# A change to a kernel

A Trainium2 kernel in Tile. Each change is traced through the code before it is run; then its result is given, and at the end why.

## The inputs

From the reference program:

~~~python
D_MODEL = 1024
BATCH = 1
SEQ = 256
DEPTH = 2
ROPE_THETA = 500000.0
Q_BLOCK = 128
NEG_INF = -1e30
NORM_EPS = 1e-6
POS_OFFSET_MAX = 512
HEAD_DIM = 64
PARTIAL_ROT = HEAD_DIM // 4
N_BRANCH = 4
BRANCH_W = 4 * HEAD_DIM
D_FF = 4 * D_MODEL
MLA_HEADS = 4
MLA_NOPE = 64
MLA_ROPE = 32
MLA_V = 64
MLA_Q_LORA = 256
MLA_KV_LORA = 128
NSA_HEADS = 4
NSA_CMP_LEN = 32
NSA_CMP_STRIDE = 16
NSA_SEL_LEN = 64
NSA_TOP_N = 8
NSA_WINDOW = 512
NSA_N_PATHS = 3
NSA_FORCED_SCORE = 1e4
FOX_HEADS = 4
DSA_HEADS = 4
IDX_HEADS = 8
IDX_DIM = 32
IDX_ROT = IDX_DIM // 4
DSA_TOP_K = 256
DSA_KEEP_DIV = 4
MLA_COLS = MLA_Q_LORA + MLA_KV_LORA + MLA_ROPE
NSA_COLS = NSA_HEADS * HEAD_DIM + 6 * HEAD_DIM + NSA_N_PATHS * NSA_HEADS
FOX_COLS = 3 * FOX_HEADS * HEAD_DIM + FOX_HEADS
DSA_COLS = DSA_HEADS * HEAD_DIM + 2 * HEAD_DIM + IDX_HEADS * IDX_DIM + IDX_DIM + IDX_HEADS
GATE_COLS = N_BRANCH * D_MODEL
IN_COLS = MLA_COLS + NSA_COLS + FOX_COLS + DSA_COLS + GATE_COLS
D_MIX = D_MODEL
def setup_inputs(seed=0):
    out = dict(first_inputs(seed))
    for name, value in second_inputs(seed + 1).items():
        if name != "x":
            out[name + "_2"] = value
    return out
def setup_inputs(seed=0):
    import zlib
    import numpy as np
    out = dict(_drawn_inputs(seed))
    spreads = {}
    factors = {'mla_q_norm_g': 8.0,
     'mla_kv_norm_g': 8.0,
     'fox_f_bias': 3.611,
     'b_a_2': 8.0,
     'conv_b_2': 5.669,
     'conv_ln_g_2': 8.0,
     'conv_ln_b_2': 8.0,
     'gla_norm_g_2': 8.0}
    for name, (base, spread) in spreads.items():
        noise = np.random.default_rng([zlib.crc32(name.encode()), seed]).standard_normal(out[name].shape)
        drawn = base * np.exp(spread * noise) if base else spread * noise
        out[name] = __import__('jax').numpy.asarray(drawn.astype(out[name].dtype))
    for name, factor in factors.items():
        out[name] = (out[name] * factor).astype(out[name].dtype)
    return out
~~~

## The kernel

This version passes the check below. Parts that the changes do not touch are left out, as marked.

~~~python
import math
from contextlib import ExitStack
import numpy as np
import concourse.bass as bass
import concourse.tile as tile
from concourse import mybir
from concourse._compat import with_exitstack
F32 = mybir.dt.float32
F32R = mybir.dt.float32r
BF16 = mybir.dt.bfloat16
I32 = mybir.dt.int32
U32 = mybir.dt.uint32
AF = mybir.ActivationFunctionType
ALU = mybir.AluOpType
AX = mybir.AxisListType
P = 128
T = 256
D = 1024
DEPTH = 2
THETA = 500000.0
NEG = -1e30
TAKEN = -1e38
NORM_EPS = 1e-6
LN_EPS = 1e-5
ALPHA = (2 * DEPTH) ** 0.25
Z_MLA, Z_NSA, Z_FOX, Z_DSA, Z_GATE = 0, 416, 1068, 1840, 2520
D_FF = 4096
D_FF2 = 2816
PROJ = 2576
def bc(ap, dim, n):
    return ap.unsqueeze(dim).to_broadcast(list(ap.shape[:dim]) + [n] + list(ap.shape[dim:]))
class Net:
    def __init__(self, ctx, tc, a, out):
        self.ctx, self.tc, self.nc, self.a, self.out = ctx, tc, tc.nc, a, out
        pool = lambda name, bufs: ctx.enter_context(tc.tile_pool(name=name, bufs=bufs))
        psum = lambda name, bufs: ctx.enter_context(
            tc.tile_pool(name=name, bufs=bufs, space=bass.MemoryType.PSUM))
# ... lines 38 to 40 left out
        self.small = pool("small", 4)
        self.pmm = psum("pmm", 3)
# ... lines 43 to 47 left out
        self.x = [self.act.tile([P, D], F32, name=f"x{t}") for t in range(2)]
    def unit(self, w, k0, nk, c0, cn, pieces=1, after=None):
        nc = self.nc
        if self.ready is not None:
            r, self.ready = self.ready, None
            return r
        raw = self.wp.tile([P, 4, 512], F32, name="raw", bufs=3)
        src = w.rearrange("(k p) n -> p k n", p=P)
        for i in range(0, nk, nk // pieces):
            j = i + nk // pieces
            nc.sync.dma_start(raw[:, i:j, :cn], src[:, k0 + i:k0 + j, c0:c0 + cn])
            if i == 0 and after is not None:
                after()
        hs, ls = [], []
        for k in range(0, nk, 2):
            for _ in range(min(self.bg_rate // 2, len(self.bg))):
                self.bg.pop(0)()
            m = min(2, nk - k)
            self.count += 1
            wp, sfx, nb = self.wp, "", 4
            if self.wp2 and self.count % 5 in [4]:
                wp, sfx, nb = self.wp2, "2", 1
            h = wp.tile([P, 2, 512], F32R, name="whi" + sfx, bufs=nb)
            lo = wp.tile([P, 2, 512], F32R, name="wlo" + sfx, bufs=nb)
            nc.scalar.copy(h[:, :m, :cn], raw[:, k:k + m, :cn])
            self.turn += 1
            eng = nc.gpsimd if self.share and self.share[self.turn % len(self.share)] else nc.vector
            eng.tensor_sub(lo[:, :m, :cn], raw[:, k:k + m, :cn], h[:, :m, :cn].bitcast(F32))
            for i in range(m):
                hs.append(h[:, i, :cn])
                ls.append(lo[:, i, :cn])
        return hs, ls
    def flush_bg(self):
        while self.bg:
            self.bg.pop(0)()
    def scratch_bank(self):
        return self.pS.tile([P, 2, T], F32, name="S").rearrange("p a b -> p (a b)")
    def linear(self, xT, K, w, cols, evac, kbase=0, mid=None, spare=False, bg_rate=None):
        nc = self.nc
        for c0, cn in cols:
            ps = [self.scratch_bank() if spare else self.pmm.tile([P, 512], F32, name="mm") for _ in range(2)]
            if mid is not None:
                share, self.share, self.turn = self.share, [1,0,1,1], 0
                us = [self.unit(w, k0, min(4, K - k0), c0, cn) for k0 in range(0, K, 4)]
                self.share = share
                for t in range(2):
                    if t == 1:
                        mid()
                        mid = None
                    for i, u in enumerate(us):
                        self.products(ps[t][:, :cn], xT, kbase + 4 * i, t, *u, i == 0, i == len(us) - 1)
                for t in range(2):
                    self.evacuate(evac, t, c0, cn, ps[t][:, :cn])
                continue
            for k0 in range(0, K, 4):
                nk = min(4, K - k0)
                hs, ls = self.unit(w, k0, nk, c0, cn)
                for t in range(2):
                    o = ps[t][:, :cn]
                    self.products(o, xT, kbase + k0, t, hs, ls, k0 == 0, k0 + nk == K)
                    self.bg_rate = self.bg_rate if bg_rate is None else bg_rate
                    if k0 + nk == K:
                        self.evacuate(evac, t, c0, cn, o)
    def wide_banks(self):
        return [[self.pmm.tile([P, 512], F32, name="mm") for _ in range(2)],
                [self.scratch_bank() for _ in range(2)]]
    def wide(self, xT, K, w, evac, done):
        ps = self.wide_banks()
        first = K % 4 or 4
        starts = [0] + list(range(first, K, 4))
        for k0 in starts[:-1]:
            nk = first if k0 == 0 else 4
            for n in range(2):
                u = self.unit(w, k0, nk, n * 512, 512)
                for t in range(2):
                    self.products(ps[n][t], xT, k0, t, *u, k0 == 0, False)
        self.wide_end(ps, xT, w, starts[-1], False, evac, done)
    def wide_end(self, ps, xT, w, k0, first, evac, done):
        share, self.share, self.turn = self.share, [0], 0
        us = [self.unit(w, k0, 4, n * 512, 512) for n in range(2)]
        for t in range(2):
            for n in range(2):
                self.products(ps[n][t], xT, k0, t, *us[n], first, True, self.early if t == 1 and n == 1 else None)
                evac(t, n * 512, 512, ps[n][t])
            done(t)
        self.share = share
    def products(self, o, xT, k0, t, hs, ls, first, last, within=None):
        nc, n = self.nc, len(hs)
        later, self.later = self.later, []
        for k in range(n):
            sh, sl = self.chunk(xT, k0 + k, t)
            nc.tensor.matmul(o, sh, hs[k], start=first and k == 0, stop=False)
            nc.tensor.matmul(o, sh, ls[k], start=False, stop=False)
            if k == 2 and within is not None:
                within()
            if k % 2 == 1 or k == n - 1:
                for j in range(k - k % 2, k + 1):
                    nc.tensor.matmul(o, self.chunk(xT, k0 + j, t)[1], hs[j], start=False, stop=last and j == n - 1)
        for f in later:
            f()
    def evacuate(self, evac, t, c0, cn, ps):
        f = evac(t, c0, cn, ps)
        if f is not None:
            self.later.append(f)
    def flush_later(self):
        later, self.later = self.later, []
        for f in later:
            f()
    def chunk(self, xT, k, t):
        if isinstance(xT, list):
            xT, k = xT[k // 2], k % 2
        return tuple(x[:, k, t * P:(t + 1) * P] for x in xT)
    def transposes(self, srcs, m=P):
        tp = self.ptp.tile([P, 4, P], F32, name="tp")
        for i, s in enumerate(srcs):
            self.nc.tensor.transpose(tp[:m, i, :], s, self.ident)
        return tp[:m, :len(srcs), :]
    def split_T(self, src, nk, dst, k0, t, scale=None):
        if isinstance(dst, list):
            assert nk % 2 == 0
            tp = self.transposes([src[:, k * P:(k + 1) * P] for k in range(nk)])
            for j in range(0, nk, 2):
                self.split(tp[:, j:j + 2], dst[(k0 + j) // 2], 0, 2, t, scale)
            return
        tp = self.transposes([src[:, k * P:(k + 1) * P] for k in range(nk)])
        return self.split(tp, dst, k0, nk, t, scale)
    def split(self, tp, dst, k0, nk, t, scale):
        nc = self.nc
        h = dst[0][:, k0:k0 + nk, t * P:(t + 1) * P]
        lo = dst[1][:, k0:k0 + nk, t * P:(t + 1) * P]
        if scale is None:
            a = nc.scalar.copy(h, tp)
            b = nc.vector.tensor_sub(lo, tp, h.bitcast(F32))
        else:
            a = nc.scalar.activation(h, tp, AF.Copy, scale=scale)
            b = nc.vector.scalar_tensor_tensor(lo, tp, scale, h.bitcast(F32), op0=ALU.mult, op1=ALU.subtract)
        return a, b
    def pair(self, pool, K, name, bufs=1):
        return (pool.tile([P, K, T], F32R, name=name + "h", bufs=bufs),
                pool.tile([P, K, T], F32R, name=name + "l", bufs=bufs))
    def bcast(self, src, n, name, bufs=1, pool=None, eng=None):
        g = (pool or self.act).tile([P, n], F32, name=name, bufs=bufs)
        (eng or self.nc.sync).dma_start(g, bass.AP(tensor=src.tensor, offset=src.offset, ap=[[0, P], [1, n]]))
        return g
    def rsqrt(self, ms, eps, n):
        nc = self.nc
        e = self.small.tile([P, n], F32, name=f"rse{n}")
        nc.vector.tensor_scalar(e, ms, eps, None, op0=ALU.add)
        r = self.small.tile([P, n], F32, name=f"rsq{n}", bufs=8)
        nc.gpsimd.tensor_tensor(r, e, self.mhalf[:, :n], op=ALU.pow)
        return r
    def recip(self, s, n, name="rcp"):
        r = self.small.tile([P, n], F32, name=f"{name}{n}", bufs=6)
        self.nc.vector.reciprocal(r, s)
        return r
    def constants(self):
        nc, c = self.nc, self.const
        self.ident = c.tile([P, P], F32, name="ident")
        ones = c.tile([P, 2, P], F32, name="ones")
        nc.vector.memset(ones, 1.0)
        self.ones = ones
        zeros = c.tile([P, T], F32, name="zeros")
        nc.vector.memset(zeros, 0.0)
        nc.gpsimd.affine_select(self.ident, ones[:, 0, :], [[-1, P]], ALU.is_equal, 0.0, base=0, channel_multiplier=1)
        self.ident_r = c.tile([P, P], F32R, name="ident_r")
        nc.scalar.copy(self.ident_r, self.ident)
        self.nident_r = c.tile([P, P], F32R, name="nident_r")
        nc.vector.tensor_scalar(self.nident_r, self.ident, NEG, None, op0=ALU.mult)
        mneg = c.tile([P, P], F32, name="mneg")
        nc.gpsimd.affine_select(mneg, zeros[:, :P], [[-1, P]], ALU.is_ge, NEG, base=0, channel_multiplier=1)
        self.mneg_r = c.tile([P, P], F32R, name="mneg_r")
        nc.vector.tensor_copy(self.mneg_r, mneg)
        self.mhalf = c.tile([P, 8], F32, name="mhalf")
        nc.gpsimd.memset(self.mhalf, -0.5)
        self.triones = c.tile([P, 2, P], F32, name="triones")
# ... lines 223 to 225 left out
    def block1_constants(self, pool):
        nc, c = self.nc, pool
        self.invalid = c.tile([P, 2, T], F32, name="invalid")
# ... lines 229 to 231 left out
        self.cmp_bias = c.tile([P, 2, 15], F32, name="cmp_bias")
        self.cmp_on = c.tile([P, 2, 15], F32, name="cmp_on")
# ... lines 234 to 237 left out
        hl = c.tile([8, 2], F32, name="hl")
# ... lines 239 to 241 left out
        sel = c.tile([8, 4], F32, name="sel")
        s2 = c.tile([8, 4], F32, name="sel2")
# ... lines 244 to 246 left out
        sp = c.tile([8, 4, 2], F32R, name="sel_p")
        sn = c.tile([8, 4, 2], F32R, name="sel_n")
# ... lines 249 to 252 left out
    def rope_tables(self, pool):
# ... lines 254 to 259 left out
        with self.tc.tile_pool(name="rope_tmp", bufs=1) as tp:
            inv = tp.tile([P, n], F32, name="inv")
            for i, v in enumerate(cols):
                nc.vector.memset(inv[:, i:i + 1], v)
            pi = tp.tile([P, 2], I32, name="pos_i")
            pos = self.a["positions"]
            nc.sync.dma_start(pi, bass.AP(tensor=pos.tensor, offset=pos.offset, ap=[[1, P], [P, 2]]))
            pf = tp.tile([P, 2], F32, name="pos_f")
            nc.vector.tensor_copy(pf, pi)
            ang = tp.tile([P, 2, n], F32, name="ang")
            nc.vector.tensor_tensor(ang, bc(pf, 2, n), bc(inv, 1, 2), op=ALU.mult)
            q = tp.tile([P, 2, n], F32, name="q")
# ... lines 272 to 282 left out
            sn = tp.tile([P, 2, n], F32, name="sn")
            nc.scalar.activation(sn, ang, AF.Sin)
            ab = tp.tile([P, 2, n], F32, name="ab")
            nc.vector.scalar_tensor_tensor(ab, ang, -1.0, ang, op0=ALU.mult, op1=ALU.max)
            nc.vector.tensor_scalar(ab, ab, -1.0, float(np.float32(math.pi / 2)), op0=ALU.mult, op1=ALU.add)
            cs = tp.tile([P, 2, n], F32, name="cs")
# ... lines 289 to 291 left out
            for rot in (32, 16, 8):
                h = rot // 2
                ct = pool.tile([P, 2, rot], F32, name=f"cos{rot}")
                st = pool.tile([P, 2, rot], F32, name=f"sin{rot}")
# ... lines 296 to 301 left out
    def apply_rope(self, view, rot, t, eng):
        nh = view.shape[1]
        h = rot // 2
        ct, st = self.rope[rot]
        u = self.small.tile([P, 9, 32], F32, name="rope_u", bufs=2)[:, :nh, :rot]
        eng.tensor_tensor(u[:, :, :h], view[:, :, h:rot], bc(st[:, t, :h], 1, nh), op=ALU.mult)
        eng.tensor_tensor(u[:, :, h:], view[:, :, :h], bc(st[:, t, h:], 1, nh), op=ALU.mult)
        eng.tensor_tensor(view[:, :, :rot], view[:, :, :rot], bc(ct[:, t, :], 1, nh), op=ALU.mult)
        eng.tensor_tensor(view[:, :, :rot], view[:, :, :rot], u, op=ALU.add)
    def prep_half(self, t, c, g, xT, ssq, square=True):
        nc = self.nc
        sl = slice(c * 512, (c + 1) * 512)
        xg = self.act.tile([P, 512], F32, name="xg", bufs=2)
        nc.vector.tensor_mul(xg, self.x[t][:, sl], g[:, sl])
        last = self.split_T(xg, 4, xT, c * 4, t)
        if square:
            self.square(t, c, ssq)
        return last
    def square(self, t, c, ssq):
        junk = self.act.tile([P, 512], BF16, name="junk", bufs=1)
        self.nc.scalar.activation(junk, self.x[t][:, c * 512:(c + 1) * 512], AF.Square, scale=1.0 / 32,
                                  accum_out=ssq[:, c:c + 1])
    def rms_stats(self, ssq, what):
        nc = self.nc
        s = self.small.tile([P, 1], F32, name="ms")
        nc.gpsimd.tensor_tensor(s, ssq[:, 0:1], ssq[:, 1:2], op=ALU.add)
        r = self.rsqrt(s, NORM_EPS, 1)
        if what == "half":
            h = self.small.tile([P, 1], F32, name="rhalf")
            nc.gpsimd.tensor_scalar(h, r, 0.5, None, op0=ALU.mult)
            return r, h
        if what == "square":
            h = self.small.tile([P, 1], F32, name="rsquare")
# ... lines 335 to 337 left out
    def new_xT(self):
        return self.pair(self.act, 8, "xT")
    def new_ssq(self):
        return [self.small.tile([P, 2], F32, name="ssq") for _ in range(2)]
    def block1(self):
        nc, a = self.nc, self.a
        xT, ssq = self.new_xT(), self.new_ssq()
        x = a["x"]
        g = self.act.tile([P, D], F32, name="gain", bufs=1)
        src = a["norm1_g"][0]
        def load(t, c):
            sl = slice(c * 512, (c + 1) * 512)
            nc.sync.dma_start(self.x[t][:, sl], x[0, t * P:(t + 1) * P, sl])
        def load_gain(c):
            nc.sync.dma_start(g[:, c * 512:(c + 1) * 512],
                              bass.AP(tensor=src.tensor, offset=src.offset + c * 512, ap=[[0, P], [1, 512]]))
        def second():
            load(0, 1)
            load_gain(1)
        load(0, 0)
        load_gain(0)
        last = self.prep_half(0, 0, g, xT, ssq[0], square=False)
        with self.tc.issue_after(last[1].ins):
            self.ready = self.unit(a["w_in"][0], 0, 4, 0, 504, pieces=2, after=second)
            last = self.prep_half(0, 1, g, xT, ssq[0], square=False)
        with self.tc.issue_after(last[0].ins), self.tc.issue_after(last[1].ins):
            for c in range(2):
                load(1, c)
# ... lines 366 to 369 left out
        with self.tc.tile_pool(name="b1const", bufs=1) as cpool:
            self.cpool = cpool
            for l in range(DEPTH):
                r = [self.rms_stats(ssq[t], "half") for t in range(2)]
                xT, ssq = self.attn_layer(l, xT, r)
                r2 = [self.rms_stats(ssq[t], "square")[1] for t in range(2)]
                if l < DEPTH - 1:
                    xT, ssq = self.ff_layer(l, xT, r2)
        self.mp = self.ctx.enter_context(self.tc.tile_pool(name="mem", bufs=1))
        self.block2_constants(self.mp)
        self.memory()
        return self.ff_layer(DEPTH - 1, xT, r2)[1]
    def memory(self):
        nc, a = self.nc, self.a
        self.memT = self.pair(self.mp, 8, "memT")
        for t in range(2):
            for c in range(2):
                m = self.act.tile([P, 512], F32, name="xg", bufs=2)
                nc.sync.dma_start(m, a["mem_2"][0, t * P:(t + 1) * P, c * 512:(c + 1) * 512])
                self.split_T(m, 4, self.memT, c * 4, t)
    def ff_layer(self, l, xT, r2):
        nc, a = self.nc, self.a
        last = l == DEPTH - 1
        with self.tc.tile_pool(name=f"ff{l}", bufs=1) as pool:
            hT = self.pair(pool, D_FF // P, "hT")
            def ev_up(t, c0, cn, ps):
                r = pool.tile([P, 512], F32, name="relu", bufs=2)
                nc.scalar.activation(r, ps, AF.Relu)
                nc.vector.tensor_mul(r, r, r)
                return lambda: self.split_T(r, 4, hT, c0 // P, t)
# ... lines 400 to 404 left out
            else:
                self.fg = [self.bcast(a["final_g"][c:c + 512], 512, "xg", 2) for c in (0, 512)]
                self.border = self.next_norm(a["ln0_g_2"], a["ln0_b_2"], lambda t, g, b: self.final_norm(t, ssq, g, b))
                self.xw = [self.mp.tile([P, D], F32, name=f"xw{t}") for t in range(2)]
                self.bnst = [self.small.tile([P, 2, 6], F32, name="bnst") for _ in range(2)]
            def ev_down(t, c0, cn, ps):
                xs = self.x[t][:, c0:c0 + cn]
                nc.vector.scalar_tensor_tensor(xs, ps, r2[t], xs, op0=ALU.mult, op1=ALU.add)
                if not last:
                    self.prep_half(t, c0 // 512, g, nxT, ssq[t])
                else:
                    junk = self.act.tile([P, 512], BF16, name="junk", bufs=1)
                    c = c0 // 512
                    nc.scalar.activation(junk, xs, AF.Square, scale=1.0 / 32, accum_out=ssq[t][:, c:c + 1])
                    if t == 0:
                        self.border_stats(t, c)
# ... lines 421 to 425 left out
    def attn_layer(self, l, xT, r):
        nc, a = self.nc, self.a
        w = a["w_in"][l]
        with self.tc.tile_pool(name=f"attn{l}", bufs=1) as pool:
            self.ap = pool
            z = [pool.tile([P, Z_GATE], F32, name=f"z{t}") for t in range(2)]
            def ev_z(t, c0, cn, ps):
                o = z[t][:, c0:c0 + cn]
                if t == 0:
                    nc.scalar.activation(o, ps, AF.Copy, scale=r[t][0])
                else:
                    nc.vector.tensor_scalar(o, ps, r[t][0], None, op0=ALU.mult)
# ... lines 438 to 440 left out
            def ev_gate(t, c0, cn, ps):
                o = pool.tile([P, 512], F32, name="th", bufs=8)
                nc.scalar.activation(o, ps, AF.Tanh, scale=r[t][1])
                th[t] = th.get(t, {})
                th[t][(c0 - Z_GATE) // 512] = o
# ... lines 446 to 461 left out
                def ev(t, c0, cn, ps):
                    c = c0 // 512
                    m = mixed[t][:, c0:c0 + cn]
                    q = th[t].pop(2 * n + c)
                    if n == 0:
                        nc.vector.scalar_tensor_tensor(m, q, 1.0, ps, op0=ALU.add, op1=ALU.mult)
                        return
                    nc.vector.scalar_tensor_tensor(q, q, 1.0, ps, op0=ALU.add, op1=ALU.mult)
                    (nc.vector if n == 3 else nc.gpsimd).tensor_tensor(m, m, q, op=ALU.add)
                    if n == 3:
                        self.split_T(m, 4, mT, c * 4, t, scale=0.5)
# ... lines 473 to 482 left out
            def ev_out(t, c0, cn, ps):
                xs = self.x[t][:, c0:c0 + cn]
                nc.vector.tensor_tensor(xs, ps, xs, op=ALU.add)
                self.prep_half(t, c0 // 512, g2, nxT, ssq[t])
            self.linear(mT, 8, a["w_out"][l], [(0, 512), (512, 512)], ev_out)
        return nxT, ssq
    def attend(self, t, S, O, V, gate=None, shared=False, first=True, last=True):
        nc, pool = self.nc, self.ap
        nk = (t + 1) * P
        nm = self.small.tile([P, 4], F32, name="nmax")
# ... lines 493 to 495 left out
        pe = pool.tile([P, 4, T], F32, name="pexp", bufs=2)
        sums = self.small.tile([P, 4], F32, name="sums")
# ... lines 498 to 504 left out
        for kt in range(t + 1):
            tp = self.transposes([pe[:, h, kt * P:(kt + 1) * P] for h in range(4)])
            pt = pool.tile([P, 4, P], F32, name="pT", bufs=2)
# ... lines 508 to 511 left out
            self.weighted(O, pt, lambda h: V(kt, h), shared, first and kt == 0, last and kt == t)
    def weighted(self, O, pt, V, shared, first, last):
        nc = self.nc
        for b in range(2):
            rows = slice(64 * b, 64 * b + 64)
            if shared:
                nc.tensor.matmul(O[rows, :, :], V(b), pt.rearrange("p (i b) q -> p i b q", b=2)[:, :, b, :],
                                 start=first, stop=last, skip_group_check=True)
            else:
                for i in range(2):
                    nc.tensor.matmul(O[rows, i, :], V(2 * i + b), pt[:, 2 * i + b, :], start=first and i == 0,
                                     stop=last and i == 1, skip_group_check=True)
    def new_O(self):
        return self.pO.tile([P, 4, P], F32, name="O")[:, :2, :]
    def scores(self, t, q, k, pre=None, mask=None):
        nc = self.nc
        nk = (t + 1) * P
        S = [self.pS.tile([P, 2, T], F32, name="S") for _ in range(2)]
# ... lines 530 to 542 left out
    def mla(self, l, z, oT):
# ... lines 544 to 547 left out
        for t in range(2):
            ms = self.small.tile([P, 2], F32, name="mla_ms")
            c = z[t][:, 0:384]
            junk = self.act.tile([P, 512], BF16, name="junk", bufs=1)
# ... lines 552 to 560 left out
        k = [pool.tile([P, 4, 96], F32, name=f"mla_k{t}") for t in range(2)]
        v = [pool.tile([P, 4, 64], F32, name=f"mla_v{t}") for t in range(2)]
        qT = pool.tile([P, 4, T], F32, name="qkT", bufs=2)[:96]
        kT = pool.tile([P, 4, T], F32, name="qkT", bufs=2)[:96]
        def ev_q(t, c0, cn, ps):
            nc.scalar.copy(q[t], ps.rearrange("p (h d) -> p h d", h=4))
            self.apply_rope(q[t][:, :, 64:96], 32, t, nc.vector)
            tp = self.transposes([q[t][:, h, :] for h in range(4)], 96)
            nc.scalar.activation(qT[:, :, t * P:(t + 1) * P], tp, AF.Copy, scale=96.0 ** -0.5)
        def ev_kv(t, c0, cn, ps):
            pv = ps.rearrange("p (h d) -> p h d", h=4)
            nc.gpsimd.tensor_copy(k[t][:, :, 64:96], bc(z[t][:, 384:416], 1, 4))
            nc.vector.tensor_copy(k[t][:, :, :64], pv[:, :, :64])
            nc.scalar.copy(v[t], pv[:, :, 64:])
            tp = self.transposes([k[t][:, h, :] for h in range(4)], 96)
            nc.vector.tensor_copy(kT[:, :, t * P:(t + 1) * P], tp)
        self.linear(cT, 2, a["mla_w_uq"][l], [(0, 384)], ev_q)
        self.linear(cT, 1, a["mla_w_ukv"][l], [(0, 512)], ev_kv, kbase=2)
        for t in range(2):
            S = self.scores(t, lambda h, t: qT[:, h, t * P:(t + 1) * P], lambda h, nk: kT[:, h, :nk])
            O = self.new_O()
            self.attend(t, S, O, lambda kt, h: v[kt][:, h, :])
            self.split(O, oT, 0, 2, t, None)
    def half(self, h):
        return slice((h % 2) * 64, (h % 2) * 64 + 64)
    def nsa(self, l, z, oT):
        nc, a, pool = self.nc, self.a, self.ap
        B = Z_NSA
        wk = self.wp.tile([P, 4, 512], F32, name="raw", bufs=3).rearrange("p a (m d) -> p (a m) d", d=64)
        wk = wk.rearrange("p (a m) d -> p a m d", a=2)
        nc.sync.dma_start(wk, a["nsa_cmp_w"][l].rearrange("a (m p) d -> p a m d", p=P))
        pe = pool.tile([32, P], F32, name="cmp_pe")
        nc.sync.dma_start(pe, a["nsa_cmp_pe"][l].rearrange("a (m j) d -> (a m) (j d)", j=2))
        qk = pool.tile([P, 4, T], F32, name="qkT", bufs=2)
        qT, kT = qk[:, 0:2], qk[:, 2:4]
        cT = pool.tile([P, 2, T], F32, name="cT")
        gw = [pool.tile([P, 12], F32, name=f"nsa_g{t}") for t in range(2)]
        for t in range(2):
# ... lines 599 to 601 left out
            dup = pool.tile([P, 4, P], F32, name="dup", bufs=1).rearrange("p a (b d) -> p a b d", b=2)
# ... lines 603 to 617 left out
        tp = self.ptp.tile([P, 4, P], F32, name="tp")
        nc.tensor.transpose(tp[:, 0, 0:32], pe, self.ident[0:32, 0:32])
        peT = pool.tile([P, 2, 16], F32, name="cmp_peT")
        nc.vector.tensor_copy(peT.rearrange("p a m -> p (a m)"), tp[:, 0, 0:32])
        blk = pool.tile([P, 2, 16, 15], F32, name="cmp_blk")
# ... lines 623 to 626 left out
        pc = self.ptp.tile([P, 4, P], F32, name="tp")
# ... lines 628 to 631 left out
        kc = pool.tile([P, 15], F32, name="kcmp")
        vc = pool.tile([15, 64], F32, name="vcmp")
# ... lines 634 to 637 left out
        def cmp_weights():
            S = [self.pS.tile([P, 2, T], F32, name="S") for _ in range(2)]
            s = pool.tile([P, 2, 4, 15], F32, name="cmp_s")
# ... lines 641 to 649 left out
            nm = self.small.tile([P, 8], F32, name="cmp_nm", bufs=2)
# ... lines 651 to 654 left out
            sm = self.small.tile([P, 8], F32, name="cmp_sum", bufs=2)
# ... lines 656 to 663 left out
        for t in range(2):
            O = self.new_O()
            tp = self.transposes([p_cmp[:, t, h, :] for h in range(4)], 15)
            pt = pool.tile([P, 4, P], F32, name="pT", bufs=2)[:15]
            nc.scalar.copy(pt, tp)
            self.weighted(O, pt, lambda h: vc, True, True, False)
            for i in range(2):
                S = self.scores(t, q, lambda h, nk: kT[self.half(h), i, :nk])
# ... lines 672 to 674 left out
    def fox(self, l, z, oT):
        nc, a, pool = self.nc, self.a, self.ap
        B = Z_FOX
        fb = self.bcast(a["fox_f_bias"][l], 4, "fox_b", 1, pool)
        y = pool.tile([P, 2, 4], F32, name="fox_y")
        for t in range(2):
            nc.gpsimd.tensor_tensor(y[:, t, :], z[t][:, B + 768:B + 772], fb, op=ALU.add)
        n = pool.tile([P, 2, 4], F32, name="fox_n")
# ... lines 683 to 687 left out
        lf = pool.tile([P, 2, 2, 4], F32, name="fox_lf")
        for i in range(2):
            nc.gpsimd.tensor_tensor(lf[:, :, i, :], y, n, op=ALU.subtract)
        pc = self.ptp.tile([P, 4, P], F32, name="tp")
# ... lines 692 to 696 left out
        ch = pool.tile([8, T], F32R, name="fox_ch")
        nc.scalar.copy(ch, cps)
        t2 = pool.tile([8, T], F32, name="fox_t2")
        nc.vector.tensor_scalar(t2, cps, self.hl[:, 1:2], None, op0=ALU.mult)
        cT = pool.tile([8, T], F32R, name="fox_cT")
        nc.vector.scalar_tensor_tensor(cT, ch.bitcast(F32), self.hl[:, 0:1], t2, op0=ALU.mult, op1=ALU.add)
        qk = pool.tile([P, 4, T], F32, name="qkT", bufs=2)
# ... lines 704 to 709 left out
        for t in range(2):
            def pre(h, o, nk):
                nc.tensor.matmul(o, cT[:, t * P:(t + 1) * P], self.sel_p(h, nk), start=False, stop=False,
                                 skip_group_check=True)
                nc.tensor.matmul(o, self.sel_n(h, P), cT[:, :nk], start=False, stop=False, skip_group_check=True)
            S = self.scores(t, lambda h, t: qT[self.half(h), h // 2, t * P:(t + 1) * P],
                            lambda h, nk: kT[self.half(h), h // 2, :nk], pre=pre)
            O = self.new_O()
            self.attend(t, S, O, lambda kt, h: z[kt][:, B + 512 + h * 64:B + 576 + h * 64])
            self.split(O, oT, 0, 2, t, None)
    def dsa(self, l, z, oT):
        nc, a, pool = self.nc, self.a, self.ap
        B = Z_DSA
        qk = pool.tile([P, 4, T], F32, name="qkT", bufs=2)
        qT, kT = qk[:, 0:2], qk[:, 2:4]
        iT = pool.tile([P, 2, T], F32, name="cT")
        wi = [self.small.tile([P, 8], F32, name="dsa_w") for _ in range(2)]
        for t in range(2):
# ... lines 728 to 730 left out
            dup = pool.tile([P, 4, P], F32, name="dup", bufs=1)
# ... lines 732 to 741 left out
        for t in range(2):
            nk = (t + 1) * P
            acc = pool.tile([P, T], F32, name="dsa_acc", bufs=2)
            nc.gpsimd.tensor_scalar(acc[:, :nk], self.invalid[:, t, :nk], NEG, None, op0=ALU.mult)
            for j in range(4):
                S = self.pS.tile([P, 2, T], F32, name="S")
# ... lines 748 to 751 left out
                rl = pool.tile([P, 2, T], F32, name="dsa_relu", bufs=2)
# ... lines 753 to 757 left out
            for it in range(8):
                m8 = self.small.tile([P, 8], F32, name="dsa_m8", bufs=2)
                nc.vector.max(m8, acc[:, :nk])
                nc.vector.match_replace(acc[:, :nk], m8, acc[:, :nk], TAKEN)
            off = pool.tile([P, T], F32R, name="dsa_off", bufs=2)
# ... lines 763 to 765 left out
        for t in range(2):
            S = self.scores(t, lambda h, t: qT[self.half(h), h // 2, t * P:(t + 1) * P],
                            lambda h, nk: kT[self.half(h), 0, :nk], mask=masks[t])
            O = self.new_O()
            self.attend(t, S, O, lambda kt, h: z[kt][:, B + 320:B + 384], shared=True)
            self.split(O, oT, 0, 2, t, None)
    def layer_norm(self, t, src, n, g, b, dst):
        nc = self.nc
        nch = (n + 511) // 512
        st = self.small.tile([P, 2, 6], F32, name="bnst")
        for c in range(nch):
            nc.vector.bn_stats(st[:, c, :], src[:, c * 512:(c + 1) * 512])
        mv = self.small.tile([P, 2], F32, name="bnmv")
        nc.vector.bn_aggr(mv, st[:, :nch, :])
        self.normalize(src, n, mv, self.rsqrt(mv[:, 1:2], LN_EPS, 1), g, b, dst)
    def normalize(self, src, n, mv, r, g, b, dst):
        nc = self.nc
        for c in range(0, n, 512):
            sl = slice(c, min(n, c + 512))
            nc.vector.scalar_tensor_tensor(dst[:, sl], src[:, sl], mv[:, 0:1], g[:, sl], op0=ALU.subtract, op1=ALU.mult)
            nc.vector.scalar_tensor_tensor(dst[:, sl], dst[:, sl], r, b[:, sl], op0=ALU.mult, op1=ALU.add)
    def final_norm(self, t, ssq, g, b):
# ... lines 788 to 791 left out
        e = self.small.tile([P, 1], F32, name="fe")
        nc.vector.tensor_tensor(e, ssq[t][:, 0:1], ssq[t][:, 1:2], op=ALU.add)
        nc.vector.tensor_scalar(e, e, NORM_EPS, LN_EPS, op0=ALU.add, op1=ALU.mult)
        mv = self.small.tile([P, 2], F32, name="bnmv")
        nc.vector.bn_aggr(mv, self.bnst[t])
        v = self.small.tile([P, 1], F32, name="fvar")
        nc.vector.tensor_tensor(v, mv[:, 1:2], e, op=ALU.add)
        q = self.small.tile([P, 1], F32, name="fq")
        nc.gpsimd.tensor_tensor(q, v, self.mhalf[:, :1], op=ALU.pow)
        self.normalize(self.xw[t], D, mv, q, g, b, self.x[t])
    def border_stats(self, t, c):
        sl = slice(c * 512, (c + 1) * 512)
        self.nc.vector.tensor_mul(self.xw[t][:, sl], self.x[t][:, sl], self.fg[c])
        self.nc.vector.bn_stats(self.bnst[t][:, c, :], self.xw[t][:, sl])
    def half_T(self, t, c):
        return self.transposes([self.x[t][:, c * 512 + k * P:c * 512 + (k + 1) * P] for k in range(4)])
    def stats(self, t):
        for c in range(2):
            self.nc.vector.bn_stats(self.bnst[t][:, c, :], self.x[t][:, c * 512:(c + 1) * 512])
    def norm(self, t, g, b):
        nc = self.nc
        mv = self.small.tile([P, 2], F32, name="bnmv")
        nc.vector.bn_aggr(mv, self.bnst[t])
        self.normalize(self.x[t], D, mv, self.rsqrt(mv[:, 1:2], LN_EPS, 1), g, b, self.x[t])
    def next_norm(self, g, b, first=None):
        nc = self.nc
        gb = self.gb = self.gain_bias(g, b)
        if first is None:
            self.bnst = [self.small.tile([P, 2, 6], F32, name="bnst") for _ in range(2)]
        norm = first or self.norm
        def evac(t, c0, cn, ps):
            xs = self.x[t][:, c0:c0 + cn]
            nc.vector.scalar_tensor_tensor(xs, xs, ALPHA, ps, op0=ALU.mult, op1=ALU.add)
            if t == 0:
                nc.vector.bn_stats(self.bnst[t][:, c0 // 512, :], xs)
        tp = []
        def done(t):
            if t == 0:
                norm(0, *gb)
            else:
                self.xT = self.new_xT()
                for c in range(2):
                    self.split(tp[0] if c == 0 else self.half_T(0, 1), self.xT, c * 4, 4, 0, None)
        self.early = lambda: tp.append(self.half_T(0, 0))
        def mid():
            if first is None:
                self.stats(1)
            norm(1, *gb)
            for c in range(2):
                self.split(self.half_T(1, c), self.xT, c * 4, 4, 1, None)
        return evac, done, mid
    def gain_bias(self, g, b):
        return self.bcast(g, D, "gain"), self.bcast(b, D, "beta", 1, self.mp)
    def block2_constants(self, pool):
        nc, c = self.nc, pool
        self.tri16 = c.tile([P, P], F32, name="tri16")
        self.suf16 = c.tile([P, P], F32, name="suf16")
        self.trim = c.tile([P, P], U32, name="trim")
        self.alT = c.tile([17, T], F32, name="alT")
        nc.gpsimd.memset(self.tri16, 0.0)
        nc.gpsimd.memset(self.suf16, 0.0)
        with self.tc.tile_pool(name="b2tmp", bufs=1) as tmp:
            sixteenth = tmp.tile([P, P], F32, name="sixteenth")
            nc.gpsimd.memset(sixteenth, 1.0 / 16)
            maskf = tmp.tile([P, P], F32, name="tri_f")
            nc.gpsimd.memset(maskf, 0.0)
            for i in range(2):
                sl = slice(i * 64, (i + 1) * 64)
                nc.gpsimd.affine_select(self.tri16[sl, sl], sixteenth[sl, :64], [[1, 64]], ALU.is_ge, 0.0,
                                        base=0, channel_multiplier=-1)
                nc.gpsimd.affine_select(self.suf16[sl, sl], sixteenth[sl, :64], [[-1, 64]], ALU.is_gt, 0.0,
                                        base=0, channel_multiplier=1)
                nc.gpsimd.affine_select(maskf[sl, sl], self.ones[sl, 0, :64], [[1, 64]], ALU.is_ge, 0.0,
                                        base=0, channel_multiplier=-1)
            nc.vector.tensor_copy(self.trim, maskf)
        nc.gpsimd.memset(self.alT, 1.0)
    def block2(self, ssq):
        nc, a = self.nc, self.a
        with self.tc.tile_pool(name="b2const", bufs=1) as cpool:
            self.b2pool, mid = cpool, self.border[2]
            for l in range(DEPTH):
                with self.tc.tile_pool(name=f"kv{l}", bufs=1) as kv:
                    self.kT = kv.tile([P, 8, T], F32, name="xkT")
                    self.V = [kv.tile([P, D], F32, name=f"xv{t}") for t in range(2)]
                    with self.tc.tile_pool(name=f"mix{l}", bufs=1) as pool:
                        mid = self.mixer(l, pool, self.xT, mid)
                    with self.tc.tile_pool(name=f"cross{l}", bufs=1) as pool:
                        mid = self.cross(l, pool, self.xT, mid)
                mid = self.swiglu(l, self.xT, mid)
    def kv(self, l, lo, hi):
        nc = self.nc
        kT, V = self.kT, self.V
        def ev_k(t, c0, cn, ps):
            ks = self.act.tile([P, 512], F32, name="xg", bufs=2)
            nc.scalar.copy(ks, ps)
            def rest():
                tp = self.transposes([ks[:, g * P:(g + 1) * P] for g in range(4)])
                nc.scalar.copy(kT[:, c0 // P:c0 // P + 4, t * P:(t + 1) * P], tp)
            return rest
        def ev_v(t, c0, cn, ps):
            nc.scalar.copy(V[t][:, c0 - D:c0 - D + cn], ps)
        for i in range(lo, hi):
            self.linear(self.memT, 8, self.a["w_xkv_2"][l], [(i * 512, 512)], ev_k if i < 2 else ev_v)
    def mixer(self, l, pool, xT, mid):
# ... lines 896 to 899 left out
        pj = [pool.tile([P, PROJ - 1024], F32, name=f"pj{t}") for t in range(2)]
        self.att = [pool.tile([P, 4, P], F32, name=f"att{t}") for t in range(2)]
        self.st = [pool.tile([P, 2, T], F32, name=f"gla_s{i}") for i in range(3)]
        uT = pool.tile([P, 4, 30 + T], F32, name="uT")
        nc.gpsimd.memset(uT[:, :, 0:30], 0.0)
        cw = pool.tile([P, 512], F32, name="cth", bufs=2)[:32]
        nc.sync.dma_start(cw[0:31, :], a["conv_w_2"][l])
        nc.sync.dma_start(cw[31:32, :], a["conv_b_2"][l:l + 1, :])
        wa = pool.tile([17, T], F32, name="wa2")
# ... lines 909 to 913 left out
        cwT = pool.tile([P, 4, 32], F32, name="convwT")
        tp = self.ptp.tile([P, 4, P], F32, name="tp")
# ... lines 916 to 918 left out
        def ev_ca(t, c0, cn, ps):
            nc.scalar.copy(ca[t], ps)
        def ev_cg(t, c0, cn, ps):
            th = pool.tile([P, 512], F32, name="cth", bufs=2)
            nc.scalar.activation(th, ps, AF.Tanh, scale=0.5)
            nc.vector.scalar_tensor_tensor(ca[t], th, 1.0, ca[t], op0=ALU.add, op1=ALU.mult)
            def rest():
                tp = self.transposes([ca[t][:, g * P:(g + 1) * P] for g in range(4)])
                nc.scalar.activation(uT[:, :, 30 + t * P:30 + (t + 1) * P], tp, AF.Copy, scale=0.5)
            return rest
        def ev_pj(t, c0, cn, ps):
            nc.scalar.copy(pj[t][:, c0 - 1024:c0 - 1024 + cn], ps)
        self.linear(xT, 8, w, [(0, 512)], ev_ca, mid=mid)
        self.wp2 = self.b2pool
        self.linear(xT, 8, w, [(512, 512)], ev_cg, spare=True)
# ... lines 934 to 937 left out
        def tap(g, j):
            u = uT[:, g, j:j + T]
            if j == 0 and g % 2 == 0:
                self.cps = self.pmm.tile([P, 512], F32, name="mm")[:, :T]
            if j == 0 and g % 2 == 1:
                self.cps2 = self.pO.tile([P, 4, P], F32, name="O").rearrange("p a b -> p (a b)")[:, :T]
# ... lines 944 to 956 left out
        self.linear(xT, 8, w, [(2188, 388), (1024, 388), (1412, 388), (1800, 388)], ev_pj, bg_rate=6)
# ... lines 958 to 963 left out
        for t in range(2):
# ... lines 965 to 967 left out
            th = pool.tile([P, 512], F32, name="cth", bufs=2)
# ... lines 969 to 972 left out
        ps = self.wide_banks()
# ... lines 974 to 977 left out
        evac, done, mid = self.next_norm(a["ln1_g_2"][l], a["ln1_b_2"][l])
        self.wide_end(ps, cT, w, 0, False, evac, done)
        return mid
    def gla(self, pool, pj, wa, gg, cat, cT):
        nc = self.nc
        q0, k0, v0, r0, a0 = 0, 256, 512, 1024, 1536
        zs = pool.tile([P, 2, T], F32, name="gla_z")
        zp = self.pS.tile([P, 2, T], F32, name="S")
# ... lines 986 to 991 left out
        n = pool.tile([P, 2, T], F32, name="gla_n")
# ... lines 993 to 997 left out
        bp = self.pS.tile([P, 2, T], F32, name="S")
        sp = self.pS.tile([P, 2, T], F32, name="S")
# ... lines 1000 to 1004 left out
        eb = pool.tile([P, 2, T], F32, name="gla_eb")
        en = pool.tile([P, 2, T], F32, name="gla_en")
        ek = pool.tile([P, 2, T], F32, name="gla_n")
        nc.scalar.activation(eb, bp, AF.Exp)
        nc.scalar.activation(en, bp, AF.Exp, scale=-1.0)
        nc.scalar.activation(ek, sp, AF.Exp)
        qe = eb
        dec = pool.tile([P, 2, 4], F32, name="gla_dec")
# ... lines 1013 to 1022 left out
        for c in range(3):
            U = self.pS.tile([P, 2, T], F32, name="S")
# ... lines 1025 to 1037 left out
        for t in range(2):
            ts = slice(t * P, (t + 1) * P)
            S = [self.pS.tile([P, 2, T], F32, name="S") for _ in range(2)]
# ... lines 1041 to 1047 left out
            O = self.pS.tile([P, 2, T], F32, name="S").rearrange("p a (b c) -> p (a b) c", c=P)
# ... lines 1049 to 1059 left out
            sq = pool.tile([P, 512], F32, name="cth", bufs=2).rearrange("p (a b) -> p a b", a=4)
            nc.scalar.activation(sq, O, AF.Square, scale=128.0 ** -0.5)
            ms = self.small.tile([P, 4], F32, name="gla_ms")
# ... lines 1063 to 1065 left out
            rs = pool.tile([P, 2, T], F32, name="gla_z").rearrange("p a (b c) -> p (a b) c", c=P)
# ... lines 1067 to 1074 left out
    def cross(self, l, pool, xT, mid):
        nc, a = self.nc, self.a
        kT, V = self.kT, self.V
        qT = pool.tile([P, 8, T], F32, name="xqT")
        def ev_q(t, c0, cn, ps):
            q = pool.tile([P, 512], F32, name="cth", bufs=2)
            nc.scalar.copy(q, ps)
            def rest():
                tp = self.transposes([q[:, g * P:(g + 1) * P] for g in range(4)])
                nc.scalar.activation(qT[:, c0 // P:c0 // P + 4, t * P:(t + 1) * P], tp, AF.Copy, scale=1.0 / 16)
            return rest
# ... lines 1086 to 1088 left out
        for t in range(2):
            S = [self.pS.tile([P, 2, T], F32, name="S") for _ in range(2)]
# ... lines 1091 to 1094 left out
            nm = self.small.tile([P, 4], F32, name="nmax")
            for b in range(2):
                nc.vector.tensor_reduce(nm[:, 2 * b:2 * b + 2], S[b], axis=AX.X, op=ALU.max, negate=True)
            pe = pool.tile([P, 4, T], F32, name="xp", bufs=2)
            sums = self.small.tile([P, 4], F32, name="sums")
# ... lines 1100 to 1104 left out
            for kt in range(2):
                tp = self.transposes([pe[:, h, kt * P:(kt + 1) * P] for h in range(4)])
                pt = pool.tile([P, 4, P], F32, name="xpT", bufs=4)
# ... lines 1108 to 1112 left out
            for b in range(2):
                O = self.pmm.tile([P, 512], F32, name="mm")
# ... lines 1115 to 1119 left out
                o = pool.tile([P, 512], F32, name="cth", bufs=2)
                nc.vector.tensor_tensor(o.rearrange("p (h d) -> p h d", h=2), O.rearrange("p (h d) -> p h d", h=2),
                                        bc(ri[:, 2 * b:2 * b + 2], 2, T), op=ALU.mult)
                self.split_T(o, 4, oT, 4 * b, t)
        evac, done, mid = self.next_norm(a["ln2_g_2"][l], a["ln2_b_2"][l])
        self.wide(oT, 8, a["w_xo_2"][l], evac, done)
        return mid
    def swiglu(self, l, xT, mid):
        nc, a = self.nc, self.a
        w = a["w_ffn_in_2"][l]
        with self.tc.tile_pool(name=f"ffn{l}", bufs=1) as pool:
            aT = self.pair(pool, D_FF2 // P, "aT")
            gt = {}
            def ev_g(t, c0, cn, ps):
                th = pool.tile([P, 512], F32, name="gth", bufs=4)
                nc.scalar.activation(th[:, :cn], ps, AF.Tanh, scale=0.5)
                nc.vector.scalar_tensor_tensor(th[:, :cn], th[:, :cn], 1.0, ps, op0=ALU.add, op1=ALU.mult)
                gt[t] = th
            def ev_u(t, c0, cn, ps):
                g = gt[t][:, :cn]
                nc.vector.tensor_tensor(g, g, ps, op=ALU.mult)
                return lambda: self.split_T(g, cn // P, aT, (c0 - D_FF2) // P, t, scale=0.5)
            for c in range(0, D_FF2, 512):
                cn = min(512, D_FF2 - c)
                self.linear(xT, 8, w, [(c, cn)], ev_g, mid=mid if c == 0 else None)
                self.linear(xT, 8, w, [(D_FF2 + c, cn)], ev_u)
            evac, done, mid = self.next_norm(a["ln3_g_2"][l], a["ln3_b_2"][l])
            if l == DEPTH - 1:
                self.early = None
                def done(t, gb=self.gb):
                    if t == 1:
                        self.stats(t)
                    self.norm(t, *gb)
                    for c in (0, 512):
                        nc.sync.dma_start(self.out[0, t * P:(t + 1) * P, c:c + 512], self.x[t][:, c:c + 512])
            self.wide(aT, D_FF2 // P, a["w_ffn_out_2"][l], evac, done)
        return mid
@with_exitstack
def net_kernel(ctx: ExitStack, tc: tile.TileContext, a, out):
    net = Net(ctx, tc, a, out)
    net.constants()
    ssq = net.block1()
    net.block2(ssq)
_INS = ["x", "positions", "norm1_g", "w_in", "mla_q_norm_g", "mla_w_uq", "mla_kv_norm_g", "mla_w_ukv",
        "nsa_cmp_pe", "nsa_cmp_w", "fox_f_bias", "w_branch", "w_out", "norm2_g", "w_up", "w_down", "final_g",
        "mem_2", "ln0_g_2", "ln0_b_2", "w_in_2", "w_a2_2", "b_a_2", "conv_w_2", "conv_b_2", "conv_ln_g_2",
        "conv_ln_b_2", "gla_norm_g_2", "w_mix_out_2", "ln1_g_2", "ln1_b_2", "w_xq_2", "w_xkv_2", "w_xo_2",
        "ln2_g_2", "ln2_b_2", "w_ffn_in_2", "w_ffn_out_2", "ln3_g_2", "ln3_b_2"]
def kernel(**inputs):
    import concourse.bacc as bacc
    from concourse.bass_utils import run_bass_kernel_spmd
    nc = bacc.Bacc("TRN2", target_bir_lowering=False, num_devices=1)
    arrays, aps = {}, {}
    for name in _INS:
        x = np.ascontiguousarray(inputs[name])
        arrays[f"in_{name}"] = x
        aps[name] = nc.dram_tensor(f"in_{name}", x.shape, mybir.dt.from_np(x.dtype), kind="ExternalInput").ap()
    out = nc.dram_tensor("out", (1, T, D), F32, kind="ExternalOutput").ap()
    with tile.TileContext(nc) as tc:
        net_kernel(tc, aps, out)
    r = run_bass_kernel_spmd(nc, [arrays], core_ids=[0])
    return r.results[0]["out"]
~~~

## The check

Each version is built for the chip and then run in the instruction-level simulator with its race detector on. The run must end, and the outputs must be finite and agree with the reference within bounds. A version can fail by a data race, a semaphore race, a deadlock, NaN or inf, wrong values, a read of memory that it has not written, or a refusal by the build. The simulator fills memory that was never written with NaN and refuses most reads of bytes that still belong to an earlier tile. Tile gives a tile its slot at its first write; tiles of one tag take their slots in the order in which the code first writes them, while other ready work may be reordered; a deadlock over slots is found when the kernel is built.

## Change 1, to the kernel above

~~~diff
--- before.py
+++ after.py
@@ -111,8 +111,10 @@
     def wide_banks(self):
         return [[self.pmm.tile([P, 512], F32, name="mm") for _ in range(2)],
                 [self.scratch_bank() for _ in range(2)]]
-    def wide(self, xT, K, w, evac, done):
+    def wide(self, xT, K, w, evac, done, pieces=1):
         ps = self.wide_banks()
+        if pieces == 2:
+            ps[1][1] = [ps[1][1][:, :256], self.pmm.tile([P, 512], F32, name="mm")[:, :256]]
         first = K % 4 or 4
         starts = [0] + list(range(first, K, 4))
         for k0 in starts[:-1]:
@@ -120,17 +122,25 @@
             for n in range(2):
                 u = self.unit(w, k0, nk, n * 512, 512)
                 for t in range(2):
-                    self.products(ps[n][t], xT, k0, t, *u, k0 == 0, False)
+                    self.pieces(ps[n][t], xT, k0, t, *u, k0 == 0, False)
         self.wide_end(ps, xT, w, starts[-1], False, evac, done)
     def wide_end(self, ps, xT, w, k0, first, evac, done):
         share, self.share, self.turn = self.share, [0], 0
         us = [self.unit(w, k0, 4, n * 512, 512) for n in range(2)]
         for t in range(2):
             for n in range(2):
-                self.products(ps[n][t], xT, k0, t, *us[n], first, True, self.early if t == 1 and n == 1 else None)
-                evac(t, n * 512, 512, ps[n][t])
+                early = self.early if t == 1 and n == 1 else None
+                self.pieces(ps[n][t], xT, k0, t, *us[n], first, True, early, lambda c, cn, o: evac(t, n * 512 + c, cn, o))
             done(t)
         self.share = share
+    def pieces(self, ps, xT, k0, t, hs, ls, first, last, within=None, evac=None):
+        ps = ps if isinstance(ps, list) else [ps]
+        cn = 512 // len(ps)
+        for i, o in enumerate(ps):
+            cs = slice(i * cn, (i + 1) * cn)
+            self.products(o, xT, k0, t, [h[:, cs] for h in hs], [lo[:, cs] for lo in ls], first, last, within)
+            if evac is not None:
+                evac(i * cn, cn, o)
     def products(self, o, xT, k0, t, hs, ls, first, last, within=None):
         nc, n = self.nc, len(hs)
         later, self.later = self.later, []
@@ -357,7 +367,7 @@
         load(0, 0)
         load_gain(0)
         last = self.prep_half(0, 0, g, xT, ssq[0], square=False)
-        with self.tc.issue_after(last[1].ins):
+        with self.tc.issue_after(last[0].ins), self.tc.issue_after(last[1].ins):
             self.ready = self.unit(a["w_in"][0], 0, 4, 0, 504, pieces=2, after=second)
             last = self.prep_half(0, 1, g, xT, ssq[0], square=False)
         with self.tc.issue_after(last[0].ins), self.tc.issue_after(last[1].ins):
@@ -840,6 +850,32 @@
             for c in range(2):
                 self.split(self.half_T(1, c), self.xT, c * 4, 4, 1, None)
         return evac, done, mid
+    def last_norm(self, gb):
+        nc, g, b = self.nc, *gb
+        st = [self.small.tile([P, 4, 6], F32, name="bnst4") for _ in range(2)]
+        def evac(t, c0, cn, ps):
+            with self.tc.high_priority():
+                xs = self.x[t][:, c0:c0 + cn]
+                nc.vector.scalar_tensor_tensor(xs, xs, ALPHA, ps, op0=ALU.mult, op1=ALU.add)
+                for c in range(c0, c0 + cn, 256):
+                    nc.vector.bn_stats(st[t][:, c // 256, :], self.x[t][:, c:c + 256])
+        def done(t):
+            mv = self.small.tile([P, 2], F32, name="bnmv")
+            nc.vector.bn_aggr(mv, st[t])
+            r = self.rsqrt(mv[:, 1:2], LN_EPS, 1)
+            x = self.x[t]
+            for c in (0, 512):
+                sl = slice(c, c + 512)
+                nc.vector.scalar_tensor_tensor(x[:, sl], x[:, sl], mv[:, 0:1], g[:, sl], op0=ALU.subtract, op1=ALU.mult)
+            for c, cn in ((0, 512), (512, 512)):
+                sl = slice(c, c + cn)
+                if t == 0:
+                    nc.scalar.activation(x[:, sl], x[:, sl], AF.Copy, scale=r)
+                    nc.gpsimd.tensor_tensor(x[:, sl], x[:, sl], b[:, sl], op=ALU.add)
+                else:
+                    nc.vector.scalar_tensor_tensor(x[:, sl], x[:, sl], r, b[:, sl], op0=ALU.mult, op1=ALU.add)
+                nc.sync.dma_start(self.out[0, t * P:(t + 1) * P, sl], x[:, sl])
+        return evac, done
     def gain_bias(self, g, b):
         return self.bcast(g, D, "gain"), self.bcast(b, D, "beta", 1, self.mp)
     def block2_constants(self, pool):
@@ -1146,13 +1182,8 @@
             evac, done, mid = self.next_norm(a["ln3_g_2"][l], a["ln3_b_2"][l])
             if l == DEPTH - 1:
                 self.early = None
-                def done(t, gb=self.gb):
-                    if t == 1:
-                        self.stats(t)
-                    self.norm(t, *gb)
-                    for c in (0, 512):
-                        nc.sync.dma_start(self.out[0, t * P:(t + 1) * P, c:c + 512], self.x[t][:, c:c + 512])
-            self.wide(aT, D_FF2 // P, a["w_ffn_out_2"][l], evac, done)
+                evac, done = self.last_norm(self.gb)
+            self.wide(aT, D_FF2 // P, a["w_ffn_out_2"][l], evac, done, 2 if l == DEPTH - 1 else 1)
         return mid
 @with_exitstack
 def net_kernel(ctx: ExitStack, tc: tile.TileContext, a, out):
~~~

### Trace

1. The diff, hunk by hunk.
 - `wide`: new argument `pieces`. With 2, `ps[1][1]` becomes a list holding columns 0–255 of the second scratch bank (tag `S`) and columns 0–255 of a third `mm` tile from `pmm`.
 - `wide` loop and `wide_end`: `products` is reached through `self.pieces`, and `evac` is called through a lambda with a column offset.
 - new `pieces`: slices the `hs`/`ls` columns and calls `products` once per output piece.
 - `block1`: adds `issue_after(last[0].ins)` around the first weight unit and the second half's preparation.
 - new `last_norm`: tag `bnst4` in `small`, shape [P, 4, 6]; in-place normalization of `self.x[t]`, with ScalarE and GpSimd work for t = 0; output DMAs on sync.
 - `swiglu`: the last layer takes `evac, done` from `last_norm` and passes 2 pieces.

2. Shapes in `pieces`. For an ordinary entry, `isinstance(ps, list)` is false because `ps[n][t]` is a tile or a rearranged view, so it is wrapped: `cn = 512 // 1`, and `h[:, 0:512]` is the whole of `h[:, i, :cn]` with cn = 512. For the split entry cn = 256 and the slices are 0:256 and 256:512, matching two [P, 256] outputs. Every unit in `wide` and `wide_end` is loaded with 512 columns, so no slice runs short. In the mixer `wide_end(ps, cT, w, 0, False, evac, done)` gets plain banks from `wide_banks()`. The lines that fill them (974–977) are left out; they get the same structure as before, since `wide_banks` is unaltered.

3. Accumulation trips for the last layer. K = 2816 / 128 = 22, `first` = 2, `starts` = [0, 2, 6, 10, 14, 18]. At k0 = 0, nk = 2: `start=first and k == 0` holds for each of the two pieces, each on its own first matmul. Would the second piece's start wipe the first piece's partial sum? PSUM on the Trainium skill's page clears the written bits over the whole 2 KiB bank. Piece 0 is in an `S` tile and piece 1 in an `mm` tile, and each tile occupies its own bank. Middle trip k0 = 10: start and stop are both false, each piece adds onto its own columns. Last, k0 = 18: `wide_end` passes `first` = False, `last` = True; stop lands on j = 3. Six visits cover chunks 0..21 once. Columns 256–511 of the scratch bank and of the third tile are never written, and the evacuation reads only `o`, which is the 256-column slice.

4. Can the third `mm` tile get a slot? `self.pmm = psum("pmm", 3)`. Call order is ps[0][0], ps[0][1], third. First writes at k0 = 0: n = 0, t = 0 writes ps[0][0]; t = 1 writes ps[0][1]; n = 1, t = 0 writes a scratch bank; t = 1 writes scratch, then the third. The orders agree. The holders before them are tiles of `linear(..., ev_u)` and `ev_g`, whose readers are `ev_g`'s Tanh and `scalar_tensor_tensor` and `ev_u`'s multiply. None of these waits for anything in `wide`; the deferred `split_T` reads SBUF `g`, not the bank. So all three slots free up.

5. Does anything inside `wide` then ask for a fourth `mm` tile? `unit` pops `self.bg`, and `tap` allocates an `mm` tile when `j == 0 and g % 2 == 0`. Taps read `uT`, which lives in the mixer's pool, closed well before `swiglu`. The enqueueing and flushing lines are partly left out and are not guessed at; nothing printed in `swiglu` or `wide` enqueues work. `self.later` at entry holds the last `ev_u` closure for t = 1, which uses `ptp`. It is flushed after the first `products` in `wide`, ahead of chunks 20 and 21 being read at k0 = 18. `last_norm` takes no PSUM tile, and `self.early` is None, so no early transpose arises.

6. Evacuation in `wide_end`. The lambda captures t and n, but is called inside the same trip, so late binding does no harm. Calls are (0, 0, 512), (0, 512, 512), (1, 0, 512), (1, 512, 256), (1, 768, 256). For the other callers the offset is 0 and the width 512, giving the former arguments. While VectorE reads piece 0 of t = 1, TensorE writes piece 1 in another bank, so the collision rule for one bank is not touched; the read itself waits on piece 0's matmuls through the tracked dependency.

7. Statistics indices. `for c in range(c0, c0 + cn, 256)`: c0 = 0 fills st columns 0 and 1; c0 = 512 fills 2 and 3. For t = 1, c0 = 512 with cn = 256 fills 2, and c0 = 768 fills 3. All four are written before `bn_aggr(mv, st[t])`, on equal counts of 256. `done(t)` follows both n in code, and the accesses are tracked. The removed `self.stats(1)` had filled t = 1; its job is now done by `evac`. The removed `norm` used `self.bnst`; `next_norm` still creates those two tiles in the last layer, but with its `evac`, `done` and `mid` not run they have no write and no read, hence no first write to claim a slot. The returned `mid` is not called after the last layer.

8. `tc.high_priority()` around the evacuation has no printed counterpart; the Trainium skill does not say what it does. As written it is a scheduling hint. The enclosed reads of `ps` and the writes of `xs` keep their data dependencies, and the multiply-add is written before the `bn_stats` that reads it. Could raising it starve something it needs? The `lo` subtractions needed by the products are its ancestors, so they must be placed ahead of it.

9. Arithmetic and legality in `done`. `mv[:, 0:1]` and `r` are [P, 1]. First pass: (x − mean)·g over both halves. Then t = 0: `activation(..., AF.Copy, scale=r)` multiplies by the pointer scale, as `ev_z` does with `r[t][0]`; `nc.gpsimd.tensor_tensor` adds b with all operands in SBUF, so GpSimd's ban on PSUM is met. For t = 1 one VectorE instruction does both. The result is (x − mean)·g·r + b, equal to `normalize`. In-place operands have identical patterns, so no partial overlap arises. `g` and `b` come from `self.gb`, set by the `next_norm` call just above, with DMA loads ahead of use.

10. Output DMAs: slices 0:512 and 512:1024 for both t, sync queue, fp32 to fp32, each after the add that writes its slice. DMA completion order across engines is free, but the four destinations are disjoint.

11. Space: `bnst4` is 4·6·4 = 96 bytes per partition, 4 slots, 384 bytes. The total cannot be formed because several pools are left out; the growth is small. Only two `bnst4` tiles are ever written against 4 slots, so that tag cannot block.

12. `block1`'s added edge. `last` is the pair from `split`: `last[0]` is the ScalarE copy, `last[1]` the VectorE subtraction. The block's ScalarE work is the unit's `nc.scalar.copy` to `whi` and the next half's copy. Does `last[0]` need anything from the block? It needs `tp`, which needs `xg`, which needs `load(0, 0)` and `load_gain(0)`, all issued before the block. `second()`'s DMAs are on sync and gain no edge from either context. No cycle forms; `last` is rebound inside the block only after both contexts took their instruction.

13. Weighing: no certain fault appears. The riskiest new access is piece 1's write to a third `mm` bank held for the whole of `wide`. It closes on `self.pmm = psum("pmm", 3)` with no other `mm` request in the printed lines of that stretch. Remaining doubt is `high_priority`, the unwritten `bnst` tiles and the unformed SBUF total. The forecast is that the version passes.

Verdict before the run: it passes the check (chance of passing: 86 in 100).

### Result

The version passed the check.

## Why change 1 passed

A near version was refused by the build:

~~~text
ValueError: I-14168: Engine Pool is invalid for TensorScalarPtr instruction. Must be DVE. A scalar_tensor_tensor runs only on the Vector engine (DVE), and the compiler refuses the program. Use nc.vector.scalar_tensor_tensor
  line 1183, in swiglu: self.wide(aT, D_FF2 // P, a["w_ffn_out_2"][l], evac, done, 2 if l == DEPTH - 1 else 1)
  line 126, in wide: self.wide_end(ps, xT, w, starts[-1], False, evac, done)
  line 134, in wide_end: done(t)
  line 870, in done: eng.scalar_tensor_tensor(x[:, sl], x[:, sl], mv[:, 0:1], g[:, sl], op0=ALU.subtract, op1=ALU.mult)
~~~

From that version to this one:

~~~diff
--- before.py
+++ after.py
@@ -865,11 +865,14 @@
             r = self.rsqrt(mv[:, 1:2], LN_EPS, 1)
             x = self.x[t]
-            eng = nc.gpsimd if t == 0 else nc.vector
             for c in (0, 512):
                 sl = slice(c, c + 512)
-                eng.scalar_tensor_tensor(x[:, sl], x[:, sl], mv[:, 0:1], g[:, sl], op0=ALU.subtract, op1=ALU.mult)
+                nc.vector.scalar_tensor_tensor(x[:, sl], x[:, sl], mv[:, 0:1], g[:, sl], op0=ALU.subtract, op1=ALU.mult)
             for c, cn in ((0, 512), (512, 512)):
                 sl = slice(c, c + cn)
-                eng.scalar_tensor_tensor(x[:, sl], x[:, sl], r, b[:, sl], op0=ALU.mult, op1=ALU.add)
+                if t == 0:
+                    nc.scalar.activation(x[:, sl], x[:, sl], AF.Copy, scale=r)
+                    nc.gpsimd.tensor_tensor(x[:, sl], x[:, sl], b[:, sl], op=ALU.add)
+                else:
+                    nc.vector.scalar_tensor_tensor(x[:, sl], x[:, sl], r, b[:, sl], op0=ALU.mult, op1=ALU.add)
                 nc.sync.dma_start(self.out[0, t * P:(t + 1) * P, sl], x[:, sl])
         return evac, done
~~~

The place most easily broken is the engine choice in `done` for t = 0. The near version set `eng = nc.gpsimd if t == 0 else nc.vector`, and the build stopped at the first `eng.scalar_tensor_tensor(x[:, sl], x[:, sl], mv[:, 0:1], g[:, sl], ...)`: "Engine Pool is invalid for TensorScalarPtr instruction. Must be DVE." That rule comes from the message.

This version writes `nc.vector.scalar_tensor_tensor` in the first loop for both t. In the second loop only t = 1 keeps the fused form, on VectorE. For t = 0 it is split into `nc.scalar.activation(..., AF.Copy, scale=r)` and `nc.gpsimd.tensor_tensor(..., b[:, sl], op=ALU.add)`. The near version's second call on `eng` would likely be refused too, but the build stopped before it (not run).

The split is legal and equal in value: scale is a [P, 1] operand, which the skill's ScalarE page allows; the GpSimd add has only SBUF operands; and (x − mean)·g·r + b is what `normalize` computes. The kernel before the change reached `normalize`, which already calls `nc.vector`. The third `mm` tile fits because `self.pmm = psum("pmm", 3)` and `wide_banks` takes two.

On a chip. No chip run of this version is shown, and a pass in the simulator leaves that open.

The trace in hindsight. The forecast was right. Step 9 decided it on the engine side: it matched the ScalarE scale to `ev_z`, checked that the GpSimd add has all its operands in SBUF, and matched the arithmetic to `normalize`. It did not ask which engines may run `scalar_tensor_tensor`, the point on which the near version failed. Steps 3 and 4 closed the bank split: 2 + 5 × 4 = 22 chunks, and three `mm` tiles in three slots.

The result settles, for the build and simulator, the doubts of step 13: `high_priority`, the unwritten `bnst` tiles and the SBUF total. Step 8's claim about the hint's effect was a guess; steps 2 and 5 leaned on left-out lines, and said so.

To carry over. When a change moves elementwise work to GpSimd to balance engines, check each instruction form as well as its operand memory: by the build's message `scalar_tensor_tensor` runs only on VectorE, while this version's plain SBUF `tensor_tensor` add on GpSimd was accepted.
